# A change to a kernel

A Trainium2 kernel in Tile. Each change is traced through the code before it is run; then its result is given, and at the end why.

## The inputs

From the reference program:

~~~python
D_MODEL = 1024
BATCH = 1
SEQ = 512
DEPTH = 2
MEM_LEN = 256
HEAD_DIM = 64
N_SB_HEADS = 8
N_FOX_HEADS = 8
N_MEM_HEADS = 4
MEM_HEAD_DIM = 128
SB_W = N_SB_HEADS * HEAD_DIM
FOX_W = N_FOX_HEADS * HEAD_DIM
MEM_W = N_MEM_HEADS * MEM_HEAD_DIM
N_BRANCH = 3
IN_W = 3 * SB_W + 3 * FOX_W + N_FOX_HEADS + MEM_W
D_FF = ((8 * D_MODEL // 3 + 127) // 128) * 128
Q_BLOCK = 128
RMS_EPS = 1e-6
kernel_name = 'hybrid_sb_fox_mem_macaron'
_drawn_inputs = setup_inputs
def setup_inputs(seed: int = 0) -> dict:
    key = jax.random.key(seed)
    ks = jax.random.split(key, 32)
    L = DEPTH
    def w(k, shape, fan_in):
        return jax.random.normal(k, shape, jnp.float32) * (fan_in ** -0.5)
    def gain(k, shape):
        return 1.0 + 0.05 * jax.random.normal(k, shape, jnp.float32)
    return {
        'x': jax.random.normal(ks[0], (BATCH, SEQ, D_MODEL), jnp.float32),
        'mem': jax.random.normal(ks[1], (BATCH, MEM_LEN, D_MODEL), jnp.float32),
        'ffn1_pre_g': gain(ks[2], (L, D_MODEL)),
        'ffn1_post_g': gain(ks[3], (L, D_MODEL)),
        'ffn1_w_gate': w(ks[4], (L, D_MODEL, D_FF), D_MODEL),
        'ffn1_w_up': w(ks[5], (L, D_MODEL, D_FF), D_MODEL),
        'ffn1_w_down': w(ks[6], (L, D_FF, D_MODEL), D_FF),
        'mix_pre_g': gain(ks[7], (L, D_MODEL)),
        'mix_post_g': gain(ks[8], (L, D_MODEL)),
        'w_in': w(ks[9], (L, D_MODEL, IN_W), D_MODEL),
        'b_forget': 2.0 + 0.5 * jax.random.normal(ks[10], (L, N_FOX_HEADS), jnp.float32),
        'mem_norm_g': gain(ks[11], (D_MODEL,)),
        'w_mem_kv': w(ks[12], (L, D_MODEL, 2 * MEM_W), D_MODEL),
        'w_gate': w(ks[13], (L, D_MODEL, N_BRANCH * D_MODEL), D_MODEL),
        'b_gate': 0.02 * jax.random.normal(ks[14], (L, N_BRANCH * D_MODEL), jnp.float32),
        'w_br_sb': w(ks[15], (L, SB_W, D_MODEL), SB_W),
        'w_br_fox': w(ks[16], (L, FOX_W, D_MODEL), FOX_W),
        'w_br_mem': w(ks[17], (L, MEM_W, D_MODEL), MEM_W),
        'w_out': w(ks[18], (L, D_MODEL, D_MODEL), D_MODEL),
        'ffn2_pre_g': gain(ks[19], (L, D_MODEL)),
        'ffn2_post_g': gain(ks[20], (L, D_MODEL)),
        'ffn2_w_gate': w(ks[21], (L, D_MODEL, D_FF), D_MODEL),
        'ffn2_w_up': w(ks[22], (L, D_MODEL, D_FF), D_MODEL),
        'ffn2_w_down': w(ks[23], (L, D_FF, D_MODEL), D_FF),
    }
def setup_inputs(seed=0):
    import zlib
    import numpy as np
    out = dict(_drawn_inputs(seed))
    spreads = {}
    factors = {'mem_norm_g': 5.854, 'b_gate': 7.169}
    for name, (base, spread) in spreads.items():
        noise = np.random.default_rng([zlib.crc32(name.encode()), seed]).standard_normal(out[name].shape)
        drawn = base * np.exp(spread * noise) if base else spread * noise
        out[name] = __import__('jax').numpy.asarray(drawn.astype(out[name].dtype))
    for name, factor in factors.items():
        out[name] = (out[name] * factor).astype(out[name].dtype)
    return out
~~~

## The kernel

This version passes the check below. Parts that the changes do not touch are left out, as marked.

~~~python
import itertools
from contextlib import ExitStack, contextmanager
import concourse.bass as bass
import concourse.tile as tile
from concourse import mybir
from concourse.masks import make_identity
from concourse._compat import with_exitstack
F32 = mybir.dt.float32
F32R = mybir.dt.float32r
BF16 = mybir.dt.bfloat16
AF = mybir.ActivationFunctionType
ALU = mybir.AluOpType
AX = mybir.AxisListType
PSUM = bass.MemoryType.PSUM
P = 128
# ... lines 16 to 45 left out
):
    nc = tc.nc
    _, S, D = x.shape
    M = mem.shape[1]
    L = w_in.shape[0]
    NT = S // P
    ND = D // P
    MT = M // P
# ... lines 54 to 58 left out
    NF = 22
    FC = 8
    NC = 2
# ... lines 62 to 65 left out
    sb = ctx.enter_context(tc.tile_pool(name="sb", bufs=1))
# ... lines 67 to 79 left out
        return sb.tile([P, S], F32, tag="f32t", bufs=5, name=name)
    BUFS = {"u": 2, "v": 6, "q": 2, "k": 2, "o": 8, "tri": 2, "raw": 2, "rs": 1, "cs": 1, "wh": 4, "wl": 4, "f": 4}
    def stile(shape, tag, name, dt=F32R):
        return sb.tile(shape, dt, tag=tag, bufs=BUFS[tag], name=name)
    def blk(tag, name):
        return stile([P, 2, S], tag, name)
    def pbank(tag, name):
        return ps.tile([P, S], F32, tag=tag, bufs=4, name=name)
# ... lines 88 to 91 left out
    def vectors():
# ... lines 93 to 127 left out
        at = next(k for k in reversed(range(len(traced))) if traced[k] is mark or traced[k].name == mark.name) + 1
# ... lines 129 to 136 left out
    HALVES = (slice(0, S // 2), slice(S // 2, S))
    FULL = slice(0, S)
    def split(h_ap, l_ap, src, scale=None, later=False):
        if scale is None:
            both = [nc.scalar.copy(h_ap, src)]
            make = lambda: nc.vector.tensor_tensor(l_ap, src, h_ap.bitcast(F32), ALU.subtract)
        else:
            both = [nc.scalar.activation(h_ap, src, AF.Copy, scale=scale)]
            make = lambda: nc.vector.scalar_tensor_tensor(l_ap, src, scale, h_ap.bitcast(F32), ALU.mult, ALU.subtract)
        if later:
            return make
        both.append(make())
        if Q.pinned:
            for ins in both:
                tc.keep_in_program_order(ins)
# ... lines 152 to 155 left out
    def sigmoid_neg(t, z, bias):
        log1p_exp(t, z, bias=bias)
        nc.vector.scalar_tensor_tensor(t, z, bias, t, ALU.add, ALU.max)
        nc.scalar.activation(t, t, AF.Exp, scale=-1.0)
    def mm3(pt, lh, ll, rh, rl, start, stop, free=False):
        nc.tensor.matmul(pt, lh, rh, start=start, stop=False, skip_group_check=free)
        nc.tensor.matmul(pt, lh, rl, start=False, stop=False, skip_group_check=free)
        nc.tensor.matmul(pt, ll, rh, start=False, stop=stop, skip_group_check=free)
    def gemm(pt, units, m, act, ks=None):
        last = sum(un.nk for un in units) - 1
        for un in units:
            for k in range(un.nk):
                kk = un.k0 + k
                if ks is not None and kk not in ks:
                    continue
                c = slice(m * P, (m + 1) * P)
                ah, al = act(kk)
                mm3(pt, un.h[:, k, c], un.l[:, k, c], ah, al, kk == 0, kk == last)
                yield 3 * pt.shape[1] * PE_US
    def quad_act(ts):
        return lambda k, c=FULL: (ts[k // 4][:, k % 4, 0, c], ts[k // 4][:, k % 4, 1, c])
    def list_act(ts):
        return lambda k, c=FULL: (ts[k][:, 0, c], ts[k][:, 1, c])
    PE_US = 1 / 2370.0
    class Unit:
        def __init__(self, src, k0, nk, c0, ncol, name, scale=None):
            self.tags, self.place = ("wh", "wl"), "raw"
            self.src, self.k0, self.nk, self.c0, self.ncol, self.name, self.scale = src, k0, nk, c0, ncol, name, scale
# ... lines 184 to 195 stand in the diff
        def load(self):
            if self.h is not None:
                return
            self.fetch()
            self.split_from(self.raw[:])
# ... lines 201 to 208 stand in the diff
            if isinstance(self.tags, str):
                both = stile([P, 2] + shape[1:], self.tags, "w_" + self.name)
                self.h, self.l = both[:, 0], both[:, 1]
            else:
                self.h = stile(shape, self.tags[0], "wh_" + self.name)[:]
# ... lines 214 to 227 stand in the diff
                                     .rearrange("(k p) c -> p k c", p=P))
        def fetch(self):
            if self.fetched:
# ... lines 231 to 270 stand in the diff
        def get(self, *key):
            if key not in self.got:
                self.got[key] = self.make(*key)
# ... lines 274 to 285 stand in the diff
            self.jobs.append((units, run, ready))
            return len(self.jobs)
        def step(self, limit):
            while True:
                if self.gen is None:
                    if self.at >= limit:
                        return None
                    units, run, ready = self.jobs[self.at]
                    if ready is not None and not ready():
# ... lines 295 to 299 left out
                    self.gen = run()
                for us_ in self.gen:
                    self.since += us_
                    return us_
                self.gen = None
                self.at += 1
                self.since = 0.0
        def load_ahead(self, n=AHEAD):
            ahead, i = 0, self.at + 1
            while i < len(self.jobs) and ahead < n:
                for un in self.jobs[i][0]:
# ... lines 311 to 314 left out
        def load_next(self, n):
            for units, _, _ in self.jobs[self.at + 1:]:
                for un in units:
                    if un.h is None:
                        if n == 0:
                            return
                        un.load()
                        n -= 1
        def fetch_ahead(self):
# ... lines 324 to 332 stand in the diff
        def past(self, n, us_, limit):
            self.until(n)
            while self.at == n and self.since < us_ and self.step(limit) is not None:
                pass
        def spawn(self, chain):
            self.chains.append([self.t, chain])
        def weave(self, chain, limit, must=0):
            self.chains, self.t = [], 0.0
            if chain is not None:
                self.spawn(chain)
            while self.chains or self.at < must:
                c = min(self.chains, key=lambda c: c[0]) if self.chains else None
                if c is not None and c[0] <= self.t:
                    kind, us_ = next(c[1], (None, 0.0))
                    if kind is None:
                        self.chains.remove(c)
                    elif kind == "pe":
                        self.t += us_
                    else:
                        c[0] = self.t + us_
                    continue
                dt = self.step(limit)
                if dt is not None:
                    self.t += dt
                else:
                    assert self.chains or self.at >= must
                    self.t = max([self.t] + [min(c[0] for c in self.chains)] if self.chains else [self.t])
    Q = Queue()
    hT = []
    hsave = nc.dram_tensor("hsave", (NT, P, D), F32, kind="Internal").ap()
    HF = (slice(0, S), slice(S, D))
    FULL_D = slice(0, D)
    def new_h(name):
        hT[:] = [stile([P, D], "o", f"h{name}_{t}", F32) for t in range(NT)]
    assert D == 32 * 32
    RS = -16.0
    def rstd(st, a, b=None):
        s, m, y, w = st[:, a:a + 1], st[:, 3:4], st[:, 4:5], st[:, 5:6]
        if b is None:
            nc.scalar.activation(y, s, AF.Ln, bias=eps_t[:])
            nc.vector.tensor_scalar(m, s, D * EPS, None, ALU.add)
        else:
            nc.vector.tensor_scalar(m, s, st[:, b:b + 1], D * EPS, ALU.add, ALU.add)
            nc.scalar.activation(y, m, AF.Ln)
        nc.scalar.activation(y, y, AF.Exp, scale=-0.5)
# ... lines 378 to 380 left out
    class Sub:
        def __init__(self, name, g_post, g_pre, half, tag, slack=0.0):
            self.slack = slack
            self.name, self.g_post, self.g_pre, self.half, self.tag = name, g_post, g_pre, half, tag
            self.done, self.us = set(), []
        def ready(self, tiles):
            return lambda: self.done.issuperset(tiles)
        def begin(self):
            self.fs = [stile([P, D], "f", f"f{self.name}_{t}", F32) for t in range(NT)]
        def gains(self, quick=False):
            if quick:
                ones, rows = tmp("ones")[0:1, 0:P], [tmp(f"grow{hf}")[0:1] for hf in range(2)]
# ... lines 393 to 404 left out
            self.sf, self.sh = ([sb.tile([P, 6], F32, tag="ns" + x, bufs=NT, name=f"n{x}{self.name}_{t}")
                                 for t in range(NT)] for x in "fh")
        def squared(self, src, st, a, junk):
            nc.scalar.activation(junk, src, AF.Square, accum_out=st[:, a:a + 1])
        def scaled(self, dst, src, hf):
            c = RS * (0.5 if self.half else 1.0)
            nc.vector.scalar_tensor_tensor(dst, src, c, self.gp[:, HF[hf]], ALU.mult, ALU.mult)
        def alloc(self):
            if not self.us:
                self.us = [stile([P, 4, 2, S], "u", f"us_{self.name}_{i}") for i in range(2)]
# ... lines 415 to 418 left out
        def residual(self, t):
            r = rstd(self.sf[t], 0, 1)
            f, h = self.fs[t], hT[t]
            if self.g_pre is None:
                for c in HF:
                    nc.vector.scalar_tensor_tensor(h[:, c], f[:, c], r, h[:, c], ALU.mult, ALU.add)
                    nc.sync.dma_start(out[0, t * P:(t + 1) * P, c], h[:, c])
            else:
                nc.vector.scalar_tensor_tensor(h[:], f[:], r, h[:], ALU.mult, ALU.add)
                self.squared(h[:], self.sh[t], 0, f[:])
        def normed(self, t, parts=(FULL_D,)):
            r = rstd(self.sh[t], 0)
            for c in parts:
                nc.vector.scalar_tensor_tensor(self.fs[t][:, c], hT[t][:, c], r, self.gq[:, c], ALU.mult, ALU.mult)
        def turned(self, t):
            self.alloc()
            ts_ = slice(t * P, (t + 1) * P)
            for hf in range(2):
                pt = pbank("z", f"ut{self.name}_{t}_{hf}")
# ... lines 438 to 440 left out
                split(self.us[hf][:, :, 0, ts_], self.us[hf][:, :, 1, ts_],
                      pt[:].rearrange("p (e q) -> p e q", e=4), scale=RS)
            self.done.add(t)
        def chain(self, t):
            self.residual(t)
            if self.g_pre is not None:
                yield ("wait", W_H)
                self.normed(t)
                yield ("wait", W_U[t] + self.slack)
# ... lines 450 to 471 stand in the diff
        def halved(f, ug, uu, half):
            if half == 0:
                st["p"] = [pbank("mm", f"p{x}{name}_{f + m}") for x in "gu" for m in range(2)]
            else:
                Q.hold, Q.pinned = False, True
                Q.load_ahead()
                Q.pinned = False
            c = HALVES[half]
            for uns, pts in ((ug, st["p"][:2]), (uu, st["p"][2:])):
                for low in (False, True):
                    for un in uns:
                        for k, (m, pt) in itertools.product(range(un.nk), enumerate(pts)):
                            kk, cols = un.k0 + k, slice(m * P, (m + 1) * P)
                            wh, wl = un.h[:, k, cols], un.l[:, k, cols]
                            ah, al = act(kk, c)
                            if low:
                                nc.tensor.matmul(pt[:, c], wh, al, start=False, stop=False, skip_group_check=True)
                                nc.tensor.matmul(pt[:, c], wl, ah, start=False, stop=kk == ND - 1, skip_group_check=True)
                            else:
                                nc.tensor.matmul(pt[:, c], wh, ah, start=kk == 0, stop=False, skip_group_check=True)
                            yield (1 + low) * S // 2 * PE_US
# ... lines 493 to 507 stand in the diff
                nc.vector.tensor_tensor(f, f, pt, ALU.add)
                return f
            s = tmp(f"f{name}_{t}")
            nc.vector.tensor_tensor(s[:], f, pt, ALU.add)
            return s[:]
        def first_factor(ci, n):
            a = lambda i, j: hr[2 * ci + j][:, :, HALVES[i]]
            nm = f"{name}_{ci}_{n}"
            h, l = (stile([P, FC // 2, S // 2], "v", f"a{x}{nm}")[:] for x in "hl")
            if n == 2:
                st["s", ci] = stile([P, FC // 2, S // 2], "v", f"as{nm}", F32)[:]
            s = st.get(("s", ci))
            if n == 2:
                nc.vector.tensor_tensor(s, a(1, 0), a(1, 1), ALU.add)
            elif n == 3:
                nc.vector.tensor_tensor(s, s, a(0, 0), ALU.subtract)
            elif n == 4:
                nc.vector.tensor_tensor(s, a(0, 1), s, ALU.subtract)
# ... lines 526 to 537 stand in the diff
            if n in (0, 1, 2):
                st["b", SUM[n]] = [pbank("z", f"pd{name}_{ci}_{n}_{e}") for e in range(2)]
            pts = st["b", SUM[n]]
            h, l = st["a", ci, n]
            opens, ends = n in (0, 1, 2), n in (1, 4, 6)
            for un in uns:
                for k in range(un.nk):
                    kk = un.k0 + k
                    for e in range(2):
                        c = slice(e * P, (e + 1) * P)
                        mm3(pts[e][:], h[:, kk, c], l[:, kk, c], un.h[:, k], un.l[:, k], opens and kk == 0,
                            ends and kk == FC // 2 - 1, free=True)
                        yield 3 * S * PE_US
            i, hf = TO[n]
            for e in range(2):
                f = dst.fs[2 * i + e][:, HF[hf]]
                if ci == 0 and n in (0, 2, 3, 6):
                    nc.scalar.copy(f, pts[e][:])
# ... lines 556 to 603 stand in the diff
        def tiles(uns, hf, ts, done=None):
            pts = [pbank("mm", f"p{name}_{hf}_{t}") for t in ts]
            for un in uns:
                for k in range(un.nk):
                    kk = un.k0 + k
                    for t, pt in zip(ts, pts):
                        ah, al = act(kk, slice(t * P, (t + 1) * P))
                        mm3(pt[:], ah, al, un.h[:, k], un.l[:, k], kk == 0, kk == ktiles - 1)
                        yield 3 * S * PE_US
                if done is not None:
                    done()
            last = len(ts) == 1
            for t, src in [(t, emit(t, hf, pt[:], last)) for t, pt in zip(ts, pts)]:
                dst.result(t, hf, src)
        def late(uns, hf, t):
            Q.hold = True
            ends = t == NT - 1 and not marks["next"][0]
            yield from tiles(uns, hf, (t,), (lambda: Q.load_next(1)) if ends else None)
            Q.spawn(dst.chain(t))
            if ends:
                Q.hold = False
        uns = [[Unit(w, k, 2, hf * S, S, f"{name}_{i}_{k}") for k in range(0, ktiles, 2)] for i, hf in enumerate((0, 1, 0))]
        def first():
            for un in uns[1] + marks["next"][0]:
                un.load()
            if before is not None:
                before()
            dst.gains()
            yield from tiles(uns[0], 0, PAIRS[0])
        def second():
            again = iter(uns[2])
            yield from tiles(uns[1], 1, PAIRS[1], lambda: next(again).load())
        Q.add(uns[0], first)
        marks["next"] = [], []
        marks["late"] = Q.add([], lambda: iter(()))
        for t in PAIRS[0]:
            Q.add(uns[1] if t == 0 else [], lambda t=t: late(uns[1], 1, t))
        Q.add(marks["next"][0], second)
        for t in PAIRS[1]:
            marks["end"] = Q.add(uns[2] if t == 2 else marks["next"][1], lambda t=t: late(uns[2], 0, t))
    mem_rstd = cst.tile([P, MT, 2], F32, name="mem_rstd")
    def mem_norm(l, mn):
        mn[:] = [stile([P, ND, M], "tri", f"mn{l}_{i}") for i in range(2)]
        raws = []
        for t in range(MT):
            raw = stile([P, D], "v", f"mraw{l}_{t}", F32)
            nc.sync.dma_start(raw[:], mem[0, t * P:(t + 1) * P, :])
            if l == 0:
                ss = mem_rstd[:, t]
                nc.scalar.activation(mn[t][:, 0:D // M], raw[:].rearrange("p (a b) -> p a b", b=M), AF.Square,
                                     accum_out=ss[:, 0:1])
                nc.vector.tensor_scalar(ss[:, 0:1], ss[:, 0:1], 1.0 / D, EPS, ALU.mult, ALU.add)
                nc.scalar.activation(ss[:, 1:2], ss[:, 0:1], AF.Ln)
                nc.scalar.activation(ss[:, 1:2], ss[:, 1:2], AF.Exp, scale=-0.5)
                nc.vector.tensor_scalar(ss[:, 0:1], ss[:, 0:1], ss[:, 1:2], None, ALU.mult)
                nc.vector.tensor_scalar(ss[:, 0:1], ss[:, 0:1], ss[:, 1:2], None, ALU.mult)
                nc.vector.tensor_scalar(ss[:, 0:1], ss[:, 0:1], -0.5, 1.5, ALU.mult, ALU.add)
                nc.vector.tensor_scalar(ss[:, 1:2], ss[:, 1:2], ss[:, 0:1], None, ALU.mult)
            nc.vector.tensor_scalar(raw[:], raw[:], mem_rstd[:, t, 1:2], None, ALU.mult)
            raws.append(raw)
        yield 0.0
        for i in range(ND // 2):
            pt = pbank("z", f"mt{l}_{i}")
            for j in range(2):
                for t in range(MT):
                    nc.tensor.transpose(pt[:, j * M + t * P:j * M + (t + 1) * P],
                                        raws[t][:, (2 * i + j) * P:(2 * i + j + 1) * P], ident[:])
            for j in range(2):
                d = 2 * i + j
                src = pt[:, j * M:(j + 1) * M]
                nc.scalar.activation(mn[0][:, d], src, AF.Copy, scale=memg[:, d:d + 1])
                nc.vector.scalar_tensor_tensor(mn[1][:, d], src, memg[:, d:d + 1],
                                               mn[0][:, d].bitcast(F32), ALU.mult, ALU.subtract)
            yield 0.45
    def mem_kv(l, mn, ks, vs):
# ... lines 679 to 686 left out
        def values(c, un):
            vt = stile([P, 2, MT, 256], "v", f"mv{l}_{c}")
            pt = yield from vproj(un, mact, range(MT), f"pmv{l}_{c}")
            split(vt[:, 0].rearrange("p t c -> p (t c)"), vt[:, 1].rearrange("p t c -> p (t c)"), pt[:])
            vs.append(vt)
# ... lines 692 to 694 left out
        un = [wpair(w_mem_kv[l], ND, 512 + c * 256, f"mv{l}_{c}") for c in range(2)]
        Q.add(un[0], lambda: values(0, un[0]))
        return lambda: Q.add(un[1], lambda: values(1, un[1]))
    def vproj(units, act, tiles, name):
        pt = pbank("mm", name)
        for i, t in enumerate(tiles):
            o = pt[:, i * 256:(i + 1) * 256]
            ts_ = slice(t * P, (t + 1) * P)
            for un in units:
                for k in range(un.nk):
                    ah, al = act(un.k0 + k)
                    first = i == 0 and un.k0 + k == 0
# ... lines 707 to 712 left out
        t = stile([P, 1 + 2 * TRIW // P, P], "tri", name)
        nc.gpsimd.memset(t[:, 0].bitcast(F32), 0.0)
        return t
    def tri_part(t, part, kt, lo=0):
# ... lines 717 to 721 left out
        r, rl, _ = HEAD_ROWS[j]
# ... lines 723 to 732 left out
    def transposed(ptile, name):
        tri = tri_tile("pt" + name)
# ... lines 735 to 740 left out
    def stick_head(q, k, vts, pj, j, ot, name):
# ... lines 742 to 746 left out
        for i in reversed(range(NT)):
# ... lines 748 to 759 left out
            back = t[:, w - 1::-1]
# ... lines 761 to 772 left out
        r, ro, _ = HEAD_ROWS[j]
# ... lines 774 to 780 left out
    def fox_head(q, k, vts, pj, j, qk, ot, name, ahead):
# ... lines 782 to 794 left out
            st = sb.tile([P, 2], F32, tag="st", bufs=8, name=f"st{name}_{i}")
# ... lines 796 to 803 left out
        tri = transposed(ptile, name)
# ... lines 805 to 809 left out
    def mem_head(q, ks, vs, hd, ot, name, begun):
        scale = P ** -0.5
        pts = []
        for i2 in range(NT // 2):
            pz = pbank("z", f"z{name}_{i2}")
            for e in range(2):
                i = 2 * i2 + e
                qs = slice(i * P, (i + 1) * P)
                kk = ks[hd // 2]
# ... lines 819 to 836 left out
        tri = stile([P, 2, MT * S], "tri", "pt" + name)
# ... lines 838 to 869 left out
        cs = stile([P, S], "cs", f"cs{l}")
# ... lines 871 to 875 left out
    def mixing(l, src, ks, vs, rest, dst):
        act = lambda k, c=FULL: quad_act(src.us)(k, c)
        st, marks = {}, {}
# ... lines 879 to 886 left out
        def v_gates(br, c, un):
            st["fl"] = sb.tile([P, NT, NH], F32, tag="fl", bufs=1, name=f"fl{l}")
            for t in range(NT):
# ... lines 890 to 893 left out
                for un1 in un:
                    for k in range(un1.nk):
                        kk = un1.k0 + k
# ... lines 897 to 909 left out
        def proj(key, un, scale):
            nm = f"{key[0]}{l}_{key[1]}_{key[2]}"
# ... lines 912 to 943 left out
        def merge(br, w_br, dp, apart=False):
            ug = wpair(w_gate[l], ND, br * D + dp * 256, f"wg{l}_{br}_{dp}", scale=-1.0)
            ub = wpair(w_br[l], NP, dp * 256, f"wb{l}_{br}_{dp}")
            gate = {}
            def sigmoid(m):
                d = 2 * dp + m
                nm = f"{l}_{br}_{d}"
                pg = pbank("mm", "pg" + nm)
# ... lines 952 to 954 left out
            def run():
# ... lines 956 to 958 left out
                for m in range(2):
                    d = 2 * dp + m
                    nm = f"{l}_{br}_{d}"
# ... lines 962 to 989 left out
        marks[heads[0]] = len(Q.jobs)
        for i, (br, _) in enumerate(heads):
# ... lines 992 to 1008 left out
        down(w_out[l], ND, lambda k, c=FULL: list_act(st["ms"])(k, c), lambda t, hf, pt, last: pt, f"wo{l}", dst, marks, reload)
        def run():
# ... lines 1011 to 1014 left out
            def mems():
# ... lines 1016 to 1019 left out
                def part(g):
                    for kind, us_ in g:
                        yield (kind, us_)
                        if kind == "wait":
                            return
                gen = head(0)
                yield from part(gen)
                for i in range(NMH):
# ... lines 1028 to 1030 left out
                    for kind, us_ in gen:
                        if kind == "wait" and i + 1 == NMH:
# ... lines 1033 to 1036 left out
                    gen = following
# ... lines 1038 to 1067 left out
    subs = [Sub("x", None, (0, 0), False, "k")]
# ... lines 1069 to 1073 left out
        for _ in range(n):
            tc.keep_in_program_order(nc.tensor.matmul(wps[:], wsb[:, 0:P], wsb[:, 0:S], start=True, stop=True))
    def begin():
        sub = subs[0]
        new_h("x")
        Q.hold = True
# ... lines 1080 to 1083 left out
        ug = Q.jobs[0][0]
        for un in ug[2:]:
            un.place = "v"
        for un in ug[:2]:
            un.fetch()
        nc.sync.dma_start(hT[2][:], x[0, 2 * P:3 * P, :])
        for un in ug[2:]:
# ... lines 1091 to 1095 left out
        def turn(t, hf):
# ... lines 1097 to 1101 left out
            lows[t, hf] = split(sub.us[hf][:, :, 0, ts_], sub.us[hf][:, :, 1, ts_],
                                pt[:].rearrange("p (e q) -> p e q", e=4), scale=RS, later=True)
        def stats(t):
            sub.squared(hT[t][:], sub.sh[t], 0, sub.fs[t][:])
            return rstd(sub.sh[t], 0)
        def scaled(t, hf, r):
            nc.vector.scalar_tensor_tensor(sub.fs[t][:, HF[hf]], hT[t][:, HF[hf]], r, sub.spread[hf][:], ALU.mult, ALU.mult)
        with in_order(nc.scalar, nc.vector):
# ... lines 1110 to 1116 left out
            low0 = ug[0].split_from(ug[0].raw[:], later=True)
# ... lines 1118 to 1121 left out
            low1 = ug[1].split_from(ug[1].raw[:], later=True)
# ... lines 1123 to 1125 left out
            ug[0].loaded()
# ... lines 1127 to 1129 left out
            ug[1].loaded()
# ... lines 1131 to 1133 left out
            for un in ug[2:]:
                un.load()
            for pt, c in zip(sub.spread, HF):
                nc.scalar.copy(sub.gq[:, c], pt[:])
            sub.squared(hT[3][:], sub.sh[3], 0, sub.fs[3][:])
            sub.normed(3)
        sub.done.update((0, 1))
        for t, us_ in ((2, 6.5), (3, 3.2)):
# ... lines 1142 to 1147 stand in the diff
    wps, wsb = pbank("z", "warm"), tmp("warm").bitcast(BF16)
    nc.vector.memset(wsb[:, 0:S], 0.0)
    mc = None
# ... lines 1151 to 1157 stand in the diff
            Q.weave(begin(), ma["first"])
            more_constants()
        else:
            for part, units in zip(mc["next"], (ma["early"][:2], ma["early"][2:])):
                part.extend(units)
# ... lines 1163 to 1169 stand in the diff
    boundary(mc, mc["end"], mc["end"])
_INS = ['x', 'mem', 'ffn1_pre_g', 'ffn1_post_g', 'ffn1_w_gate', 'ffn1_w_up', 'ffn1_w_down',
        'mix_pre_g', 'mix_post_g', 'w_in', 'b_forget', 'mem_norm_g', 'w_mem_kv', 'w_gate', 'b_gate',
        'w_br_sb', 'w_br_fox', 'w_br_mem', 'w_out',
        'ffn2_pre_g', 'ffn2_post_g', 'ffn2_w_gate', 'ffn2_w_up', 'ffn2_w_down']
def kernel(**inputs):
    import numpy as _np
    import concourse.bacc as _bacc
# ... lines 1178 to 1180 left out
    for name in _INS:
        a = _np.ascontiguousarray(inputs[name])
        arrays[f"in_{name}_dram"] = a
        args.append(nc.dram_tensor(f"in_{name}_dram", a.shape, mybir.dt.from_np(a.dtype), kind="ExternalInput").ap())
    args.append(nc.dram_tensor("out_0_dram", (1, 512, 1024), F32, kind="ExternalOutput").ap())
# ... lines 1186 to 1189 left out
~~~

## The check

Each version is built for the chip and then run in the instruction-level simulator with its race detector on. The run must end, and the outputs must be finite and agree with the reference within bounds. A version can fail by a data race, a semaphore race, a deadlock, NaN or inf, wrong values, a read of memory that it has not written, or a refusal by the build. The simulator fills memory that was never written with NaN and refuses most reads of bytes that still belong to an earlier tile. Tile gives a tile its slot at its first write; tiles of one tag take their slots in the order in which the code first writes them, while other ready work may be reordered; a deadlock over slots is found when the kernel is built.

## Change 1, to the kernel above

~~~diff
--- before.py
+++ after.py
@@ -184,12 +184,10 @@
             self.h = self.raw = None
         def waits(self):
             return self.raw is None and self.h is None
-        def ring(self):
-            return self.place == "raw"
         def fetch(self):
             if not self.waits():
                 return
-            Q.fetched += self.ring()
+            Q.took(self.place, 1)
             self.raw = stile([P, self.nk, self.ncol], self.place, "raw_" + self.name, F32)
             nc.sync.dma_start(self.raw[:], self.src[self.k0 * P:(self.k0 + self.nk) * P, self.c0:self.c0 + self.ncol]
                               .rearrange("(k p) c -> p k c", p=P))
@@ -201,8 +199,7 @@
             self.loaded()
         def loaded(self):
             self.raw = None
-            if self.ring():
-                Q.fetched -= 1
+            Q.took(self.place, -1)
             Q.fetch_ahead()
         def split_from(self, raw, **how):
             shape = [P, self.nk, self.ncol]
@@ -214,14 +211,12 @@
                 self.l = stile(shape, self.tags[1], "wl_" + self.name)[:]
             return split(self.h, self.l, raw, scale=self.scale, **how)
     class BlockUnit(Unit):
-        BLOCKS = ((0, 0), (1, 0), (0, 0), None, None, (0, 1), (1, 0))
-        def __init__(self, n, src, rows, k0, nk, ncol, keep, name):
+        BLOCKS = ((0, 0), (1, 0), (0, 0), (1, 1), (1, 1), (0, 0), (1, 0))
+        def __init__(self, n, src, rows, k0, nk, ncol, keep, name, place="raw"):
             super().__init__(src, k0, nk, 0, ncol, name)
-            self.n, self.rows, self.keep, self.fetched = n, rows, keep, False
+            self.n, self.rows, self.keep, self.fetched, self.place = n, rows, keep, False, place
         def waits(self):
             return not self.fetched
-        def ring(self):
-            return self.BLOCKS[self.n] is not None
         def block(self, dst, b):
             r = (b[0] * self.rows + self.k0) * P
             return nc.sync.dma_start(dst, self.src[r:r + self.nk * P, b[1] * self.ncol:(b[1] + 1) * self.ncol]
@@ -231,40 +226,22 @@
                 return
             self.fetched = True
             if self.n == 2:
-                tc.keep_in_program_order(self.block(self.keep.get(0, self.k0), (0, 1)))
-            if self.n == 3:
-                tc.keep_in_program_order(self.block(self.keep.get(1, self.k0), (1, 1)))
-            if self.ring():
-                Q.fetched += 1
-                self.raw = stile([P, self.nk, self.ncol], "raw", "raw_" + self.name, F32)
-                self.block(self.raw[:], self.BLOCKS[self.n])
+                tc.keep_in_program_order(self.block(self.keep.get(self.k0), (0, 1)))
+            Q.took(self.place, 1)
+            self.raw = stile([P, self.nk, self.ncol], self.place, "raw_" + self.name, F32)
+            self.block(self.raw[:], self.BLOCKS[self.n])
         def load(self):
             if self.h is not None:
                 return
             self.fetch()
-            t = self.keep.get(0, self.k0) if self.n >= 2 else None
-            b = self.keep.get(1, self.k0) if self.n >= 3 else None
-            if self.n < 2:
-                src = self.raw[:]
-            elif self.n == 2:
-                nc.vector.tensor_tensor(t, t, self.raw[:], ALU.subtract)
-                src = t
-            elif self.n == 3:
-                nc.vector.tensor_tensor(t, b, t, ALU.subtract)
-                src = t
-            elif self.n == 4:
-                src = b
-            elif self.n == 5:
-                nc.vector.tensor_tensor(b, b, self.raw[:], ALU.subtract)
-                src = b
-            else:
-                nc.vector.tensor_tensor(t, t, self.raw[:], ALU.subtract)
-                src = t
+            src = raw = self.raw[:]
+            if self.n in (2, 3, 5, 6):
+                t = self.keep.get(self.k0)
+                src = raw if self.n == 5 else t
+                a, b = (t, raw) if self.n in (2, 5) else (raw, t)
+                nc.vector.tensor_tensor(src, a, b, ALU.subtract)
             self.split_from(src)
-            if self.ring():
-                self.raw = None
-                Q.fetched -= 1
-            Q.fetch_ahead()
+            self.loaded()
     class Keep:
         def __init__(self, make):
             self.make, self.got = make, {}
@@ -274,12 +251,13 @@
             return self.got[key]
     def wpair(src, ktiles, c0, name, scale=None):
         return [Unit(src, k, min(4, ktiles - k), c0, 256, f"{name}_{k}", scale) for k in range(0, ktiles, 4)]
+    RINGS = {"raw": BUFS["raw"], "o": 0}
     class Queue:
         AHEAD = 4
         def __init__(self):
             self.jobs, self.at, self.gen, self.hold = [], 0, None, False
             self.chains, self.t = [], 0.0
-            self.fetched = 0
+            self.fetched = {place: 0 for place in RINGS}
             self.pinned = False
             self.since = 0.0
         def add(self, units, run, ready=None):
@@ -324,9 +302,12 @@
             for units, _, _ in self.jobs[self.at:]:
                 for un in units:
                     if un.waits():
-                        if un.ring() and self.fetched == BUFS["raw"]:
+                        if un.place in RINGS and self.fetched[un.place] == RINGS[un.place]:
                             return
                         un.fetch()
+        def took(self, place, n):
+            if place in RINGS:
+                self.fetched[place] += n
         def until(self, n):
             while self.at < n and self.step(n) is not None:
                 pass
@@ -450,22 +431,29 @@
                 self.turned(t)
                 yield ("pe", 0.9)
     W_H, W_U = 4.8, (8.0, 7.0, 6.5, 6.5)
-    def ffn(l, src, wg, wu, wd, dst, name, spare, aside=None):
+    NG = 2
+    ORDER = (0, 2, 1, 3, 4, 5, 6)
+    SUM = (0, 1, 2, 0, 2, 0, 0)
+    TO = ((0, 0), (0, 0), (1, 1), (0, 1), (0, 1), (1, 1), (1, 0))
+    park = [nc.dram_tensor(f"park{i}", (NT, P, D), F32, kind="Internal").ap() for i in range(2 * L)]
+    def ffn(l, src, wg, wu, wd, dst, name, spare, parked, plan, aside=None):
         hid, st = {}, {}
         hr = {}
+        f0 = NC * FC
         tags = ["q"] * 2 + ["o"] * 4
         act = lambda k, c=FULL: quad_act(src.us)(k, c)
+        def hidden_rows(i):
+            if i not in hr:
+                hr[i] = stile([P, FC // 2, S], ("k", "tri")[2 * i // FC], f"hr{name}_{i}", F32)
+            return hr[i]
         def hidden(f, pg, pu):
             s = tmp(f"s{name}_{f}")
             nc.scalar.activation(s[:], pg[:], AF.Silu)
-            if f < NC * FC:
-                i = 2 * f // FC
-                if f % (FC // 2) == 0:
-                    hr[i] = stile([P, FC // 2, S], ("k", "tri")[f // FC], f"hr{name}_{i}", F32)
-                nc.vector.tensor_tensor(hr[i][:, f % (FC // 2)], pu[:], s[:], ALU.mult)
+            if f < f0:
+                nc.vector.tensor_tensor(hidden_rows(2 * f // FC)[:, f % (FC // 2)], pu[:], s[:], ALU.mult)
                 return
             nc.vector.tensor_tensor(s[:], pu[:], s[:], ALU.mult)
-            hid[f] = blk(tags[f - NC * FC], f"hid{name}_{f}")
+            hid[f] = blk(tags[f - f0], f"hid{name}_{f}")
             split(hid[f][:, 0], hid[f][:, 1], s[:])
             if f == NF - 1:
                 tc.keep_in_program_order(nc.scalar.preload_act_table_set("natural_log_exp_and_others"))
@@ -493,15 +481,125 @@
             if half == 1:
                 for m in range(2):
                     hidden(f + m, st["p"][m], st["p"][2 + m])
-        def gates(f, ug):
-            st[f] = [pbank("mm", f"pg{name}_{f + m}") for m in range(2)]
-            for m in range(2):
+                leave()
+        def leave():
+            if parked is not None:
+                for t in range(NT):
+                    nc.sync.dma_start(parked[t], hT[t][:])
+            RINGS["o"] = 2
+            Q.fetch_ahead()
+        def back():
+            new_h(f"f{name}")
+            for t in range(NT):
+                if parked is not None:
+                    nc.sync.dma_start(hT[t][:], parked[t])
+                else:
+                    nc.sync.dma_start(hT[t][:], x[0, t * P:(t + 1) * P, :])
+        def gates(f, ug, ms=range(2)):
+            if ms[0] == 0:
+                st[f] = [pbank("mm", f"pg{name}_{f + m}") for m in range(2)]
+            for m in ms:
                 yield from gemm(st[f][m][:], ug, m, act)
-        def ups(f, uu):
-            for m in range(2):
+        def ups(f, uu, ms=range(2)):
+            for m in ms:
                 pu = pbank("mm", f"pu{name}_{f + m}")
                 yield from gemm(pu[:], uu, m, act)
                 hidden(f + m, st[f][m], pu)
+        def block(i, j, part):
+            return src.us[j][:, :, part, HALVES[i]]
+        def sums():
+            whole = lambda nm: stile([P, 4, S // 2], "f", nm + name, F32)[:]
+            tt = nc.vector.tensor_tensor
+            def fp32(i, j):
+                t = whole(f"x{i}{j}")
+                tt(t, block(i, j, 0).bitcast(F32), block(i, j, 1).bitcast(F32), ALU.add)
+                return t
+            def pair(n, t):
+                h, l = (stile([P, 4, S // 2], "o" if n == 4 else "v", f"u{x}{name}_{n}")[:] for x in "hl")
+                split(h, l, t)
+                st["u", n] = h, l
+            x21 = fp32(1, 0)
+            s = fp32(1, 1)
+            yield
+            tt(s, x21, s, ALU.add)
+            pair(2, s)
+            yield
+            x11 = fp32(0, 0)
+            tt(s, s, x11, ALU.subtract)
+            pair(3, s)
+            yield
+            tt(x11, x11, x21, ALU.subtract)
+            tt(s, block(0, 1, 0).bitcast(F32), s, ALU.subtract)
+            tt(s, s, block(0, 1, 1).bitcast(F32), ALU.add)
+            yield
+            pair(4, s)
+            yield
+            pair(5, x11)
+        def beside(gen, steps, every):
+            for i, us_ in enumerate(gen):
+                if i % every == 0:
+                    next(steps, None)
+                yield us_
+            for _ in steps:
+                pass
+        def in_product(n):
+            if n in (0, 1, 6):
+                i, j = ((0, 0), (0, 1), None, None, None, None, (1, 1))[n]
+                return [block(i, j, part) for part in range(2)]
+            return st["u", n]
+        def feature_product(ci, up, n, uns):
+            nm = f"{name}{'gu'[up]}_{ci}_{n}"
+            if n in (0, 1, 2):
+                st["c", n] = [pbank("z" if n == 0 else "mm", f"pw{nm}_{e}") for e in range(2)]
+            if n == 1:
+                for e in range(2):
+                    nc.scalar.copy(st["c", 1][e][:], st["c", 0][e][:])
+            if n == 0:
+                if not up:
+                    st["s", ci] = {}
+            pts = st["c", SUM[n]]
+            h, l = in_product(n)
+            opens, ends = n in (0, 2), n in (1, 4, 6)
+            for un in uns:
+                for k in range(un.nk):
+                    kk = un.k0 + k
+                    for f in range(FC // 2):
+                        c = slice(f * P, (f + 1) * P)
+                        o = pts[f // 2][:, (f % 2) * S // 2:(f % 2 + 1) * S // 2]
+                        mm3(o, un.h[:, k, c], un.l[:, k, c], h[:, kk], l[:, kk], opens and kk == 0 and f % 2 == 0,
+                            ends and kk == FC // 2 - 1, free=True)
+                        yield 3 * (S // 2) * PE_US
+            if n == 0:
+                return
+            q = TO[n]
+            g = st["s", ci]
+            if not up and q not in g:
+                g[q] = stile([P, FC // 2, S // 2], "f", f"s{name}_{ci}_{q[0]}{q[1]}", F32)[:]
+            g = g[q]
+            r = hidden_rows(2 * ci + q[1])[:, :, HALVES[q[0]]] if up else g
+            for e in range(2):
+                p = pts[e][:].rearrange("p (f q) -> p f q", f=2)
+                re, ge = r[:, 2 * e:2 * e + 2], g[:, 2 * e:2 * e + 2]
+                if n in (2, 3):
+                    nc.scalar.copy(re, p)
+                elif n in (4, 5):
+                    nc.vector.tensor_tensor(re, re, p, ALU.add)
+                elif up:
+                    nc.vector.tensor_tensor(re, p, ge, ALU.mult)
+                else:
+                    nc.scalar.activation(re, p, AF.Silu)
+            if n in (4, 5):
+                if up:
+                    nc.vector.tensor_tensor(r, r, g, ALU.mult)
+                else:
+                    nc.scalar.activation(r, r, AF.Silu)
+        def feature_products(ci, up):
+            w, nm = (wu if up else wg)[l, :, ci * FC * P:(ci + 1) * FC * P], f"{'gu'[up]}{name}_{ci}"
+            keep = Keep(lambda k0: stile([P, 2, S], "o", f"t{nm}_{k0}", F32)[:])
+            for n in ORDER:
+                uns = [BlockUnit(n, w, ND // 2, k, 2, S, keep, f"{nm}_{n}_{k}", ("raw", "o")[k // 2])
+                       for k in range(0, ND // 2, 2)]
+                yield uns, (lambda n=n, uns=uns: feature_product(ci, up, n, uns))
         def down_out(t, hf, pt, last):
             f = dst.fs[t][:, HF[hf]]
             if not last:
@@ -526,12 +624,11 @@
             elif n == 5:
                 nc.vector.tensor_tensor(s, a(0, 0), a(1, 0), ALU.subtract)
             src = (a(0, 0), a(0, 1), s, s, s, s, a(1, 1))[n]
-            split(h, l, src, scale=-1.0 if n == 6 else None)
+            split(h, l, src)
             st["a", ci, n] = h, l
-        SUM = (0, 1, 2, 0, 2, 0, 0)
-        TO = ((0, 0), (0, 0), (1, 1), (0, 1), (0, 1), (1, 1), (1, 0))
         def product(ci, n, uns):
             if n == 0 and ci == 0:
+                RINGS["o"] = 0
                 dst.begin()
             if n < 6:
                 first_factor(ci, n + 1)
@@ -556,48 +653,54 @@
                 else:
                     nc.vector.tensor_tensor(f, f, pts[e][:], ALU.add)
         def products(ci):
-            def make(i, k0):
-                if ci == 0:
-                    return stile([P, 2, S], "qo"[i], f"bt{name}_{i}_{k0}", F32)[:]
-                if k0 == 0:
-                    st["bt", i] = stile([P, 2, 2, S], "k", f"bt{name}_{i}", F32)
-                return st["bt", i][:, k0 // 2]
-            keep, w = Keep(make), wd[l, ci * FC * P:(ci + 1) * FC * P]
+            keep = Keep(lambda k0: stile([P, 2, S], "o", f"bt{name}_{ci}_{k0}", F32)[:])
+            w = wd[l, ci * FC * P:(ci + 1) * FC * P]
             for n in range(7):
                 uns = [BlockUnit(n, w, FC // 2, k, 2, S, keep, f"d{name}_{ci}_{n}_{k}") for k in range(0, FC // 2, 2)]
                 yield uns, (lambda n=n, uns=uns: product(ci, n, uns))
-        marks, todo = {}, iter(())
-        for f in range(0, NF, 2):
+        marks, made = {}, {}
+        def plain(f):
             ug = wpair(wg[l], ND, f * P, f"g{name}_{f}")
             uu = wpair(wu[l], ND, f * P, f"u{name}_{f}")
-            if f == 0:
-                marks["early"] = ug + uu
-                for un, place in zip(ug + uu, ("tri", "tri", (spare, spare), (spare, spare))):
-                    un.tags = place
-                Q.add(ug + uu, lambda ug=ug, uu=uu: halved(0, ug, uu, 0), src.ready((0, 1)))
-                Q.add([], lambda ug=ug, uu=uu: halved(0, ug, uu, 1), src.ready(range(NT)))
-                marks["first"] = len(Q.jobs)
-                continue
-            ci = f // FC if f % FC == FC - 2 and f < NC * FC else None
-            Q.add(ug, lambda f=f, ug=ug: gates(f, ug))
-            for one in todo:
-                Q.add(*one)
-                break
-            if ci is not None:
-                Q.add([], lambda ci=ci: iter(first_factor(ci, 0) or ()))
-            Q.add(uu, lambda f=f, uu=uu: ups(f, uu))
-            if ci is not None:
-                todo = products(ci)
-            for one in todo:
-                Q.add(*one)
-                break
-            if f == FC - 2 and name == "a0":
-                Q.add([], vectors)
+            return ug, uu
+        def first_pair():
+            ug, uu = plain(f0)
+            marks["early"] = ug + uu
+            for un, place in zip(ug + uu, ("tri", "tri", (spare, spare), (spare, spare))):
+                un.tags = place
+            Q.add(ug + uu, lambda: halved(f0, ug, uu, 0), src.ready((0, 1)))
+            Q.add([], lambda: halved(f0, ug, uu, 1), src.ready(range(NT)))
+            marks["first"] = len(Q.jobs)
+        def queue(what):
+            kind, n = what[0], what[1]
+            if kind in "gu":
+                if n not in made:
+                    made[n] = plain(n)
+                ms = (what[2],) if what[-1] in (0, 1) and len(what) == 3 else range(2)
+                uns = made[n][kind == "u"]
+                run = (lambda: gates(n, uns, ms)) if kind == "g" else (lambda: ups(n, uns, ms))
+                if what[-1] == "sums":
+                    run = (lambda: beside((gates if kind == "g" else ups)(n, uns), sums(), 3))
+                Q.add(uns if ms[0] == 0 else [], run)
+            elif kind == "a":
+                Q.add([], lambda: iter(first_factor(n, 0) or ()))
+            else:
+                if what not in made:
+                    made[what] = products(n) if kind == "d" else feature_products(n, kind == "U")
+                for one in made[what]:
+                    Q.add(*one)
+                    break
+        first_pair()
+        for what in plan:
+            queue(what)
+        for what in made.values():
+            assert isinstance(what, tuple) or not list(what)
+        if name == "a0":
+            Q.add([], vectors)
         if aside is not None:
             Q.add([], aside)
-        f0 = NC * FC
         hact = lambda k, c=FULL: (hid[f0 + k][:, 0, c], hid[f0 + k][:, 1, c])
-        down(wd[l, f0 * P:], NF - f0, hact, down_out, f"d{name}", dst, marks)
+        down(wd[l, f0 * P:], NF - f0, hact, down_out, f"d{name}", dst, marks, back)
         return marks
     def down(w, ktiles, act, emit, name, dst, marks, before=None):
         PAIRS = ((0, 1), (2, 3))
@@ -1142,6 +1245,9 @@
             yield ("wait", us_)
             sub.turned(t)
             yield ("pe", 0.9)
+    PLAN = [("g", 18), ("u", 18, "sums")] + 7 * [("G", 0)] + 7 * [("U", 0)] + 7 * [("G", 1)] + 6 * [("U", 1)] \
+        + [("a", 0), ("U", 1), ("d", 0), ("d", 0), ("g", 20, 0), ("d", 0), ("d", 0), ("g", 20, 1), ("d", 0), ("d", 0),
+           ("u", 20, 0), ("a", 1), ("d", 0), ("d", 1), ("d", 1), ("u", 20, 1)] + 6 * [("d", 1)]
     def boundary(before, must, limit):
         Q.until(before["late"])
         Q.weave(None, limit, must)
@@ -1151,7 +1257,7 @@
     for l in LAYERS:
         i, mn = 3 * l, []
         ma = ffn(l, subs[i], ffn1_w_gate, ffn1_w_up, ffn1_w_down, subs[i + 1], f"a{l}", "v",
-                 lambda l=l, mn=mn: mem_norm(l, mn))
+                 park[2 * l] if l else None, PLAN, lambda l=l, mn=mn: mem_norm(l, mn))
         rest = mem_kv(l, mn, *kvs[l])
         mb = mixing(l, subs[i + 1], *kvs[l], rest, subs[i + 2])
         if l == 0:
@@ -1163,7 +1269,7 @@
             boundary(mc, mc["end"], ma["first"])
         boundary(ma, ma["end"], mb["first"])
         mb["run"]()
-        mc = ffn(l, subs[i + 2], ffn2_w_gate, ffn2_w_up, ffn2_w_down, subs[i + 3], f"c{l}", "o")
+        mc = ffn(l, subs[i + 2], ffn2_w_gate, ffn2_w_up, ffn2_w_down, subs[i + 3], f"c{l}", "o", park[2 * l + 1], PLAN)
         for part, units in zip(mb["next"], (mc["early"][:2], mc["early"][2:])):
                 part.extend(units)
         boundary(mb, mb["end"], mc["first"])
~~~

### Trace

**Step 1, the hunks.**
- Unit and BlockUnit: `ring()` goes. `Q.took(place, ±1)` counts the rings "raw" and "o". BLOCKS has a raw block for all seven products, with one kept tile per k0.
- Queue: `RINGS = {"raw": 2, "o": 0}`, and `fetched` is a dict.
- ffn head: NG, ORDER, SUM, TO and DRAM `park`. `hidden_rows(i)` picks tag "k" or "tri".
- halved, leave and back: hT is parked to DRAM after the first pair, and ring "o" opens to 2.
- sums, feature_product and feature_products: seven products for gate (G) and up (U), in tags "f", "v", "o" and PSUM "z", "mm".
- first_factor and product: the scale -1 goes, and `RINGS["o"] = 0` returns at the first down product.
- products and plan: keep moves to "o", and jobs follow `PLAN`.
- Call sites: pass park and PLAN.

**Step 2, block algebra.** The kept tile starts as B01.
- n=2: t = B01-B00.
- n=3: a,b = (raw,t), so t = B11-B01+B00.
- n=4: B11 alone.
- n=5: raw = t-B00 = B11-B01.
- n=6: t = B10-t.

The old n=6 was (t-B10) with its first factor scaled by -1, so dropping `scale=-1.0` matches. ORDER (0,2,1,3,4,5,6) keeps 2, 3, 5, 6 in sequence. The input sums are S1 = x21+x22, S2 = S1-x11, S4 = x12-S2 and S3 = x11-x21, as the down factors use. The values agree.

**Step 3, PLAN counts.** ("d",0) occurs 2+2+2+1 = 7 times. ("d",1) occurs 2+6 = 8 times for seven jobs. Does the eighth break? `for one in made[what]` on an exhausted generator runs no trip, and the later assertion finds an empty list. `what[-1] in (0, 1) and len(what) == 3` gives (0,) for ("g",20,0) and range(2) for ("g",18). This closes.

**Step 4, PSUM bits for n=1.** `nc.scalar.copy(st["c", 1][e][:], st["c", 0][e][:])` seeds an "mm" bank, and the matmuls after it have start False. The Trainium skill's PSUM page says engine writes do not set the bits, so the earlier tenant must have set all 512 columns. halved clears columns 0:256 of all four "mm" banks with its second start. Then g18 opens two banks and u18 two, each with 512 columns. pg0, pg1 and pu0 are still live when pu1 opens, so all four banks are covered. Later feature tenants write both halves: start at f%2==0 clears the bank, and f%2==1 overwrites where bits are clear. The seed survives.

**Step 5, PSUM slots.** G holds two "z" banks from n=0 to n=6, two "mm" from n=2 to n=4, and two "mm" for n=1. With four slots per tag this fits, and the next chunk's n=0 takes the other two "z".

**Step 6, tags "f" and "v".** sums takes three "f" tiles: x21, s, x11. G0 then takes four, for quadrants (1,1), (0,0), (0,1), (1,0), as the sums' tiles end. G1's four follow U0's last read of G0's. "v" holds pairs 2, 3 and 5, six tiles, until U1 n=5. ("a",0) comes after six U1 jobs. In code order this is consistent.

**Step 7, tag "o" (8 slots).** After `leave()`, hT's four tiles are read out by DMA. Then come hid 18 and 19 (2), pair 4 (2), keep (2) and ring (2): 8. RINGS["o"] is 0 until `leave()`, so `fetch_ahead` stops at the first "o" unit. Load-ahead during the second half reaches g18 and u18, four units; its body is partly left out. No fault is shown.

**Step 8, the hidden rows.** Old line: `stile([P, FC // 2, S], ("k", "tri")[f // FC], ...)` with i = 2*f//FC. So i=0,1 (f 0..7) went to "k" and i=2,3 (f 8..15) to "tri". The new line is `("k", "tri")[2 * i // FC]` with FC = 8. By hand:
- i=0: 0//8 = 0, "k".
- i=1: 2//8 = 0, "k".
- i=2: 4//8 = 0, "k".
- i=3: 6//8 = 0, "k".

The index never reaches 1. Since `hidden` no longer sees f below 16, every call is `hidden_rows(2 * ci + q[1])`, so i covers 0..3. Four tiles therefore go to tag "k", where `"k": 2` is unchanged.

**Step 9, do the first two end before the third begins?** U0 first writes hr[1] (n=2, quadrant (1,1)) and then hr[0] (n=1); both "k" slots are taken. Their last readers are the first factors of chunk 0: `a = lambda i, j: hr[2 * ci + j][:, :, HALVES[i]]`, traced from ("a",0) through d0 n=5, which calls `first_factor(0, 6)` reading a(1,1). U1 n=2 first writes hr[3] by `nc.scalar.copy(re, p)`, and this comes before ("a",0) in PLAN. So hr[3] needs a slot that only d0 can free.

**Step 10, can reordering free it?**
- U1 n=2's copy is blocked, so U1 n=4, which accumulates into the same "mm" banks through SUM[4]=2, cannot overwrite what the copy must read.
- U1 n=3's copy also goes to hr[3], so n=5 and n=6 on bank 0 are blocked too.
- U1's weights for n=4, 5 and 6 are two units each, six "wh" tiles, first written before any d0 weight. "wh" has 4 slots, and those of n=4 are not released until its matmuls run.
- d0's "wh" tiles therefore never get a slot, and d0 n=0 cannot run.
- Its first-factor tiles then stay in "v" (6 slots), where pair 5 also waits for U1 n=5. Later first factors, which must read hr[0] and hr[1], cannot all be placed.

Could the early "a" factor alone release hr[0]? No: `first_factor(0, 5)` still reads a(0,0) and a(1,0). The cycle is closed: hr[3] waits for d0, d0 for U1 n=4, and U1 n=4 for the copy into hr[3].

**Step 11, remaining places.** `back()` refills hT from park or x; in layer 0's first ffn, x is still the residual. The park DMA and its reload are ordered through the DRAM tensor by Tile. Nothing here comes earlier than the cycle.

**Step 12, weighing.** The tag index in `hidden_rows` puts four long-lived tiles in two slots, with the third's first write ahead of the first two's last reads. That holds on every schedule and is met while slots are allocated, before any simulation. The forecast is a deadlock over slots of "k", found by the build.

Verdict before the run: it deadlocks (chance of passing: 4 in 100).

### Result

The version deadlocked.

~~~text
DeadlockException: Deadlock detected!
Tile cs1_17508 (needed by I-17509, InstMemset from kernel.py::974) is waiting for a slot of tag 'cs' of pool 'sb' (bufs=1); all of that tag's slots are held by cs0_5868.
Tile hra0_3_2159 (needed by I-2160, InstTensorCopy from kernel.py::584) is waiting for a slot of tag 'k' of pool 'sb' (bufs=2); all of that tag's slots are held by hra0_0_1312, hra0_1_1245.
Tile wh_ua0_1_6_0_2292 (needed by I-2294, InstTensorCopy from kernel.py::141) is waiting for a slot of tag 'wh' of pool 'sb' (bufs=4); all of that tag's slots are held by wh_ua0_1_4_0_2162, wh_ua0_1_4_2_2168, wh_ua0_1_5_0_2230, wh_ua0_1_5_2_2237.
Tile raw_da0_0_1_0_2358 (needed by I-2359, InstDMACopy from kernel.py::222) is waiting for a slot of tag 'raw' of pool 'sb' (bufs=2); all of that tag's slots are held by raw_da0_0_0_0_2234, raw_da0_0_0_2_2296.
Tile asa0_0_2_2551 (needed by I-2552, InstTensorTensor from kernel.py::619) is waiting for a slot of tag 'v' of pool 'sb' (bufs=6); all of that tag's slots are held by aha0_0_0_2417, aha0_0_1_2503, ala0_0_0_2418, ala0_0_1_2504, uha0_5_651, ula0_5_652.
If the tiles on a line above must be live at the same time, raise bufs= for their tag or give some of them another tag.
  line 1292, in kernel: with tile.TileContext(nc) as tc:
~~~

## Trying a fix

Steps 8 to 10 found this: hra0_3 waits for "k" (bufs=2), held by hra0_0 and hra0_1. The "wh", "raw", "v" and "cs" lines follow from it. The index must be the chunk, i // 2, so that hr[2] and hr[3] return to "tri".

~~~diff
--- before.py
+++ after.py
@@ -445,5 +445,5 @@
         def hidden_rows(i):
             if i not in hr:
-                hr[i] = stile([P, FC // 2, S], ("k", "tri")[2 * i // FC], f"hr{name}_{i}", F32)
+                hr[i] = stile([P, FC // 2, S], ("k", "tri")[i // 2], f"hr{name}_{i}", F32)
             return hr[i]
         def hidden(f, pg, pu):
~~~

Two hidden-row tiles then sit in each of "k" and "tri", both with 2 slots. The "tri" weights of the first pair are read before U1, and mem_norm's tiles come after the products, so the cycle opens. The remaining risk is a fault behind it: "o" is filled to its 8 slots, and the seeded "mm" banks depend on bits set by earlier tenants. By the counts both hold, though left-out lines remain. Chance of passing: 77 in 100.

The patched version passed the check.

The run confirms that `[i // 2]` opens the slot cycle and that no second fault stops the check; the patched version was not run on a chip. The patch cures the fault and gives up no part of the change. The forecast's "By the counts both hold" goes too far: step 7 counts "o" only for the feature products, not for the down products or the return of hT, and no count shows that the seeded "mm" banks had their bits set. The one hunk was tested alone.

## Why change 1 failed

The rule that decides is that every live tile of a tag needs a slot of its own: the check's text says when a slot is taken, and `BUFS` gives the count. Before the change, `("k", "tri")[f // FC]` indexed by the feature tile and gave each chunk's pair of row tiles its own tag.

On a chip. The build stops while the instructions are being ordered, so no program exists and nothing reaches a chip.

The trace in hindsight. The forecast was right, by the right cause. Step 8 decided it by evaluating the index for i = 0 to 3, and steps 9 and 10 traced the cycle that the message confirms. Step 7 is false for the ffn that deadlocked: "hT's four tiles are read out by DMA" holds only under `if parked is not None`, and for a0 `park[2 * l] if l else None` passes None, so no such DMA exists; step 11 has the reload right. The recounts hold: seven ("d",0), eight ("d",1), six "wh" tiles for U1 n=4 to 6. Step 7 also rested partly on the left-out body of `load_ahead`. Step 6 is too broad in "until U1 n=5": that holds for pair 5 only, since pairs 2 and 3 are last read by U1 n=2 and n=3, and the message's "v" line names no tile of theirs. Step 4's "pg0, pg1 and pu0 are still live when pu1 opens" does not follow from the code: `hidden(f + m, st[f][m], pu)` reads pg0 and pu0 before the next `pbank` is written, so either may already be released and the cover of all four "mm" banks is not shown. The patched version passed, so neither the "o" ring nor the seeded "mm" banks fail in the check; that pass does not prove step 4's argument.

To carry over. When a tag-choosing expression is moved into a helper with a new argument, evaluate it for every argument value, then compare the tiles per tag with its bufs and with the order of first writes and last reads.
